# A change to a kernel

A Trainium2 kernel in Tile. Each change is traced through the code before it is run; then its result is given, and at the end why.

## The inputs

From the reference program:

~~~python
D_MODEL = 1024
BATCH = 1
SEQ = 1024
DEPTH = 2
CTX_LEN = 256
GRID_W = 64
EPS = 1e-6
N_MOD = 6
HEAD_DIM = 64
ATTN_WIDTH = D_MODEL // 2
N_HEADS = ATTN_WIDTH // HEAD_DIM
N_KV_HEADS = 2
Q_PER_KV = N_HEADS // N_KV_HEADS
ROPE_THETA = 10000.0
ATTN_BLOCK = 128
SSD_WIDTH = D_MODEL - ATTN_WIDTH
SSD_HEAD_DIM = 64
SSD_HEADS = SSD_WIDTH // SSD_HEAD_DIM
SSD_GROUPS = 2
HEADS_PER_GROUP = SSD_HEADS // SSD_GROUPS
D_STATE = 128
CONV_WIDTH = 5
SSD_CHUNK = 128
D_FF = -(-8 * D_MODEL // (3 * 256)) * 256
Q_DIM = N_HEADS * HEAD_DIM
KV_DIM = N_KV_HEADS * HEAD_DIM
BC_DIM = SSD_GROUPS * D_STATE
XBC_DIM = SSD_WIDTH + 2 * BC_DIM
IN_DIM = Q_DIM + 2 * KV_DIM + SSD_WIDTH + XBC_DIM + SSD_HEADS
IN_SPLITS = (Q_DIM, Q_DIM + KV_DIM, Q_DIM + 2 * KV_DIM, Q_DIM + 2 * KV_DIM + SSD_WIDTH,
             Q_DIM + 2 * KV_DIM + SSD_WIDTH + XBC_DIM)
kernel_name = 'hybrid_attn_ssd_dit_trunk'
_drawn_inputs = setup_inputs
def setup_inputs(seed: int = 0) -> dict:
    key = jax.random.key(seed)
    ks = jax.random.split(key, 24)
    f32 = jnp.float32
    L = DEPTH
    def nrm(k, shape, scale):
        return jax.random.normal(k, shape, f32) * scale
    def gain(k, shape):
        return 1.0 + 0.05 * jax.random.normal(k, shape, f32)
    dt0 = jnp.exp(jax.random.uniform(ks[14], (L, 2, SSD_HEADS), f32, math.log(1e-3), math.log(1e-1)))
    dt_bias = dt0 + jnp.log(-jnp.expm1(-dt0))
    a_log = jnp.log(jax.random.uniform(ks[15], (L, 2, SSD_HEADS), f32, 1.0, 16.0))
    nk = jax.random.split(ks[6], 4)
    return {
        'x': nrm(ks[0], (BATCH, SEQ, D_MODEL), 1.0),
        'c': nrm(ks[1], (BATCH, D_MODEL), 1.0),
        'ctx': nrm(ks[2], (BATCH, CTX_LEN, D_MODEL), 1.0),
        'c_ctx': nrm(ks[3], (D_MODEL,), 1.0),
        'w_mod': nrm(ks[4], (L, D_MODEL, N_MOD * D_MODEL), 0.5 * D_MODEL ** -0.5),
        'b_mod': nrm(ks[5], (L, N_MOD * D_MODEL), 0.02),
        'norm_mix_pre': gain(nk[0], (L, D_MODEL)),
        'norm_mix_post': gain(nk[1], (L, D_MODEL)),
        'norm_ffn_pre': gain(nk[2], (L, D_MODEL)),
        'norm_ffn_post': gain(nk[3], (L, D_MODEL)),
        'w_in': nrm(ks[10], (L, D_MODEL, IN_DIM), D_MODEL ** -0.5),
        'q_norm': gain(ks[11], (L, HEAD_DIM)),
        'k_norm': gain(ks[12], (L, HEAD_DIM)),
        'conv_w': nrm(ks[13], (L, CONV_WIDTH, XBC_DIM), CONV_WIDTH ** -0.5),
        'conv_b': nrm(ks[16], (L, XBC_DIM), 0.02),
        'dt_bias_fwd': dt_bias[:, 0],
        'dt_bias_bwd': dt_bias[:, 1],
        'a_log_fwd': a_log[:, 0],
        'a_log_bwd': a_log[:, 1],
        'd_skip': 1.0 + 0.1 * jax.random.normal(ks[17], (L, SSD_HEADS), f32),
        'ssd_norm': gain(ks[18], (L, SSD_WIDTH)),
        'w_out': nrm(ks[19], (L, D_MODEL, D_MODEL), D_MODEL ** -0.5),
        'w_gate': nrm(ks[20], (L, D_MODEL, D_FF), D_MODEL ** -0.5),
        'w_up': nrm(ks[21], (L, D_MODEL, D_FF), D_MODEL ** -0.5),
        'w_down': nrm(ks[22], (L, D_FF, D_MODEL), D_FF ** -0.5),
    }
def setup_inputs(seed=0):
    import zlib
    import numpy as np
    out = dict(_drawn_inputs(seed))
    spreads = {}
    factors = {'ctx': 5.034,
     'norm_ffn_post': 2.768,
     'q_norm': 8.0,
     'k_norm': 8.0,
     'conv_b': 5.386,
     'd_skip': 3.893,
     'ssd_norm': 2.801}
    for name, (base, spread) in spreads.items():
        noise = np.random.default_rng([zlib.crc32(name.encode()), seed]).standard_normal(out[name].shape)
        drawn = base * np.exp(spread * noise) if base else spread * noise
        out[name] = jnp.asarray(drawn.astype(out[name].dtype))
    for name, factor in factors.items():
        out[name] = (out[name] * factor).astype(out[name].dtype)
    return out
~~~

## The kernel

This version passes the check below. Parts that the changes do not touch are left out, as marked.

~~~python
import itertools
from contextlib import ExitStack
import numpy as np
import concourse.bass as bass
import concourse.bacc as bacc
import concourse.tile as tile
from concourse import mybir
F32 = mybir.dt.float32
F32R = mybir.dt.float32r
AF = mybir.ActivationFunctionType
ALU = mybir.AluOpType
AX = mybir.AxisListType
PSUM = bass.MemoryType.PSUM
DRAM = bass.MemoryType.DRAM
P = 128
D = 1024
KT = D // P
CTX = 256
LAT = 1024
TOK = CTX + LAT
NT = TOK // P
NCT = CTX // P
DEPTH = 2
NH = 8
HD = 64
DFF = 2816
NFF = DFF // P
EPS = 1e-6
ROWW = CTX + LAT + 6
XW = D
# ... lines 31 to 47 left out
class Trunk:
    def __init__(self, nc, tc, es, I, out):
        self.nc, self.tc, self.es, self.I, self.out = nc, tc, es, I, out
        pool = lambda name, **kw: es.enter_context(tc.tile_pool(name=name, reuse_waits="tile", **kw))
# ... lines 52 to 58 left out
        self.psm = es.enter_context(tc.tile_pool(name="psm", bufs=1, space=PSUM, reuse_waits="tile"))
        self.grp = pool("grow", bufs=1)
        self.dr = es.enter_context(tc.tile_pool(name="dr", bufs=1, space=DRAM))
        c = self.cst.tile([P, 6 * P + 2 * NT], F32, name="cst_all")
# ... lines 63 to 65 left out
        self.pick = self.cst.tile([64, 2 * NT], F32R, name="pick")
        nc.vector.tensor_copy(self.pick, c[0:64, 6 * P:6 * P + 2 * NT])
        ir = self.cst.tile([P, P], F32R, name="ident_r")
        nc.vector.tensor_copy(ir, self.ident)
        self.ident_r = ir
        self.junk = self.cst.tile([P, 512], F32, name="junk")
        self.mhalf = self.cst.tile([P, 16], F32, name="mhalf")
        nc.gpsimd.memset(self.mhalf, -0.5)
        d = lambda name, shape: self.dr.tile(shape, F32, name=name)
        self.mod_d = [d(f"mod{l}", [2, 6 * D]) for l in range(DEPTH)]
        self.x_d = [d(f"xs{i}", [TOK, D]) for i in range(2 * DEPTH)]
# ... lines 77 to 79 left out
        self.k_d = [d(f"k{l}", [P, 2, TOK]) for l in range(DEPTH)]
        self.v_d = [d(f"v{l}", [NT, P, 256]) for l in range(DEPTH)]
        self.ea_d = [d(f"ea{l}", [2, NT, 8, P]) for l in range(DEPTH)]
        self.h_d = [d(f"hs{l}", [NT, P, 2, 512]) for l in range(DEPTH)]
        self.mix_d = [d(f"mix{l}", [NT, P, 1024]) for l in range(DEPTH)]
        self.cols = {}
    def psw(self):
        return self.psm.tile([P, 512], F32, tag="w", bufs=5, name="ps_w")
    def pss(self):
        return self.psm.tile([P, 512], F32, tag="s", bufs=3, name="ps_s")
    def x(self, dt=F32, n=D):
        t = self.xp.tile([P, XW], F32, tag="x", name="xt")
        return t[:, :n] if dt is F32 else t[:, :n].bitcast(dt)
    def s2(self, dt=F32, n=512):
        t = self.s2p.tile([P, 512], F32, tag="s2", name="s2t")
        return t[:, :n] if dt is F32 else t[:, :n].bitcast(dt)
    def split(self, hi, lo, src, eng=None):
        self.nc.scalar.copy(hi, src)
        (eng or self.nc.vector).tensor_tensor(lo, src, hi.bitcast(F32), op=ALU.subtract)
    RING = 5
    def unit(self, parts, shape, dst=None, eng=None):
        nc = self.nc
        n = int(np.prod(shape))
        r = self.raw.tile([P, 1024], F32, tag="raw", name="raw_t")
        rv = r[:, :n].rearrange("p (a b) -> p a b", a=shape[0])
        for sl, ap in parts:
            nc.sync.dma_start(rv[:, :, sl], ap)
        w = dst if dst is not None else self.wr.tile([P, 2, 1024], F32R, tag="w", name="w_t")
        self.split(w[:, 0, :n], w[:, 1, :n], r[:, :n], eng)
        return w[:, :, :n].rearrange("p s (a b) -> p s a b", a=shape[0])
    def plan(self):
        I = self.I
        seq = []
        kp = lambda w, a, b: w[:, a:b].rearrange("(k p) n -> p k n", p=P)
        def chunk(l, name, c0, n, extra=None):
            w = I["w_in"][l]
            for i in range(KT // 2):
                rows = w[i * 2 * P:(i + 1) * 2 * P]
                parts = [(slice(0, n), kp(rows, c0, c0 + n))]
                m = n
                if extra:
                    parts.append((slice(n, n + extra[1]), kp(rows, extra[0], extra[0] + extra[1])))
                    m = n + extra[1]
                seq.append(((l, name, i), parts, (2, m)))
        for l in range(DEPTH):
            for ct in range(8):
                c0 = 1280 + ct * P
                seq.append(((l, "xbc", ct), [(slice(0, P), kp(I["w_in"][l], c0, c0 + P))], (KT, P)))
            chunk(l, "kv", 512, 256, (2304, 8))
            chunk(l, "q", 0, 512)
            chunk(l, "z", 768, 512)
            for kt in range(self.RING):
                seq.append(((l, "o", kt), [(slice(0, 1024), I["w_out"][l][kt * P:(kt + 1) * P, :].unsqueeze(1))], (1, 1024)))
            for grp in range(2 if l == 0 else 1):
                order = [("g", 0), ("u", 0), ("d", 0)]
                for ff in range(1, NFF):
                    order += [("g", ff), ("u", ff), ("d", ff)]
                for kind, ff in order:
                    if kind == "d":
                        seq.append(((l, kind, grp, ff), [(slice(0, 1024), I["w_down"][l][ff * P:(ff + 1) * P, :].unsqueeze(1))], (1, 1024)))
                    else:
                        w = I["w_gate" if kind == "g" else "w_up"][l]
                        seq.append(((l, kind, grp, ff), [(slice(0, P), kp(w, ff * P, (ff + 1) * P))], (KT, P)))
        self.seq, self.nemit, self.freed, self.U = seq, 0, set(), {}
    def pump(self):
        while self.nemit < len(self.seq):
            i = self.nemit
            if i >= self.RING and self.seq[i - self.RING][0] not in self.freed:
                return
            key, parts, shape = self.seq[i]
            self.U[key] = self.unit(parts, shape, None, None if key[1] in "zo" else self.nc.gpsimd)
            self.nemit += 1
    def free(self, *key):
        self.freed.add(key)
        del self.U[key]
        self.pump()
    def mm3(self, out, st, mv, first, last):
        mm = self.nc.tensor.matmul
        mm(out, st[0], mv[0], start=first, stop=False)
        mm(out, st[0], mv[1], start=False, stop=False)
        mm(out, st[1], mv[0], start=False, stop=last)
    def rstd(self, ss, n, w=1):
        nc = self.nc
        r = self.sm.tile([P, 16], F32, tag="rstd", name="rstd_t")[:, :w]
        nc.gpsimd.tensor_scalar(r, ss, 1.0 / n, EPS, op0=ALU.mult, op1=ALU.add)
        nc.gpsimd.tensor_tensor(r, r, self.mhalf[:, :w], op=ALU.pow)
        return r
    def row_rstd(self, parts, n):
        nc = self.nc
        ss = self.sm.tile([P, 4], F32, tag="ss", name="ss_t")
        for i, a in enumerate(parts):
            nc.scalar.activation(self.junk[:, :a.shape[-1]], a, AF.Square, accum_out=ss[:, i:i + 1])
        if len(parts) == 2:
            nc.gpsimd.tensor_tensor(ss[:, 2:3], ss[:, 0:1], ss[:, 1:2], op=ALU.add)
            return self.rstd(ss[:, 2:3], n)
        return self.rstd(ss[:, 0:1], n)
    def silu_c(self):
        nc = self.nc
        ps = self.psw
        c16 = self.cst.tile([16, P], F32, name="c16")
        nc.sync.dma_start(c16[0:8], self.I["c"].rearrange("o (k p) -> (o k) p", p=P))
        nc.sync.dma_start(c16[8:16], self.I["c_ctx"].rearrange("(k p) -> k p", p=P))
        nc.scalar.activation(c16, c16, AF.Silu)
        t = ps()
        nc.tensor.transpose(t[:, 0:16], c16, self.ident[:16, :16])
        self.cT = self.cst.tile([P, KT, 32], F32, name="cT")
        nc.vector.memset(self.cT, 0.0)
        nc.vector.tensor_copy(self.cT[:, :, 0:2], t[:, 0:16].rearrange("p (v k) -> p k v", v=2))
    def mod_section(self, l, sec, tiles, ps):
        nc = self.nc
        acc = ps()
        for kt in range(KT):
            r = tiles(kt)
            for j in range(4):
                nc.tensor.matmul(acc[32 * j:32 * j + 32, 0:256], self.cT[:, kt, :], r[:, j * 256:(j + 1) * 256], start=kt == 0,
                                 stop=kt == KT - 1, tile_position=(0, 32 * j))
            if kt < KT - 1:
                yield
        bm = self.s2(n=256)
        nc.gpsimd.memset(bm, 0.0)
        for j in range(4):
            c0 = sec * D + j * 256
            nc.sync.dma_start(bm[32 * j:32 * j + 2], self.I["b_mod"][l:l + 1, c0:c0 + 256].broadcast_to([2, 256]))
        nc.vector.tensor_tensor(bm, bm, acc[:, 0:256], op=ALU.add)
        for j in range(4):
            nc.sync.dma_start(self.mod_d[l][:, sec * D + j * 256:sec * D + (j + 1) * 256], bm[32 * j:32 * j + 2])
        yield
    def mod_src(self, l, sec, kt):
        return self.I["w_mod"][l, kt * P:(kt + 1) * P, sec * D:(sec + 1) * D]
    def mod_stream(self, l, secs, ps):
        for sec in secs:
            def tiles(kt):
                r = self.raw.tile([P, 1024], F32, tag="raw", name="raw_m")
                self.nc.sync.dma_start(r, self.mod_src(l, sec, kt))
                return r
            yield from self.mod_section(l, sec, tiles, ps)
    def mod_first(self):
        st = {}
        for sec, tag in ((0, "hb"), (1, "ha")):
            st[sec] = self.big.tile([P, KT, 1024], F32, tag=tag, name="mod_st")
            for kt in range(KT):
                self.nc.sync.dma_start(st[sec][:, kt], self.mod_src(0, sec, kt))
        for sec in range(2):
            for _ in self.mod_section(0, sec, lambda kt: st[sec][:, kt], self.psw):
                pass
    def mod_cols(self, l, which):
        nc = self.nc
        ps = self.psw
        s0 = 3 * which
        rows = self.s2(n=P)
# ... lines 230 to 237 left out
        cc = self.cst.tile([P, 40], F32, name=f"cols{l}{which}")
# ... lines 239 to 243 left out
    def pre_scale(self, xs):
        for a in xs:
            r = self.row_rstd([a[:, 0:512], a[:, 512:1024]], D)
            self.nc.gpsimd.tensor_scalar(a, a, r, 1.0, op0=ALU.mult, op1=ALU.mult)
    def pre_flip(self, xs, span, i, l, which):
        nc = self.nc
        ps = self.psw
        cc = self.cols[l, which]
        n = len(xs) * P
# ... lines 253 to 255 left out
        dst = self.hT[nm]
        for k2 in range(0, KT, 2):
            t = ps()
            h = self.s2()
            for k in range(2):
                kt = k2 + k
                for j, a in enumerate(xs):
                    nc.tensor.transpose(t[:, k * n + j * P:k * n + (j + 1) * P], a[:, kt * P:(kt + 1) * P], self.ident)
            for k in range(2):
                kt = k2 + k
                nc.scalar.activation(h[:, k * n:(k + 1) * n], t[:, k * n:(k + 1) * n], AF.Identity,
                                     bias=cc[:, 8 * v + kt:8 * v + kt + 1], scale=cc[:, 16 + 8 * v + kt:17 + 8 * v + kt])
            hv = h[:, 0:2 * n].rearrange("p (k n) -> p k n", k=2)
            hi = dst[:, k2:k2 + 2, 0, col0:col0 + n]
            nc.gpsimd.tensor_scalar(hi, hv, 1.0, 1.0, op0=ALU.mult, op1=ALU.mult)
            nc.vector.tensor_tensor(dst[:, k2:k2 + 2, 1, col0:col0 + n], hv, hi.bitcast(F32), op=ALU.subtract)
    def x_src(self, i, t):
        if i < 0:
            return self.I["ctx"][0, t * P:(t + 1) * P, :] if t < NCT else self.I["x"][0, (t - NCT) * P:(t - NCT + 1) * P, :]
        return self.x_d[i][t * P:(t + 1) * P, :]
    def hT_alloc(self, which):
        n = CTX if which == "hc" else 512
        return self.big.tile([P, KT, 2, n], F32R, tag=which, name=which)
    def hslice(self, t):
        if t < 2:
            return self.hT["hc"], t * P
        if t < 6:
            return self.hT["ha"], (t - 2) * P
        return self.hT["hb"], (t - 6) * P
    SPANS = (("hc", 0, 256), ("ha", 256, 512), ("hb", 768, 512))
    def w_tok(self, l, name, m, tiles, proc, filler=None):
        tail = None
        for t in tiles:
            h, o = self.hslice(t)
            p = self.pss()
            for kt in range(KT):
                u = self.U[l, name, kt // 2]
                self.mm3(p[:, :m], (h[:, kt, 0, o:o + P], h[:, kt, 1, o:o + P]), (u[:, 0, kt % 2], u[:, 1, kt % 2]),
                         kt == 0, kt == KT - 1)
                if t == tiles[-1] and kt % 2:
                    self.free(l, name, kt // 2)
            nxt = proc(t, p)
# ... lines 298 to 304 left out
    def xbc(self, l, filler=None, before=()):
        nc, tc = self.nc, self.tc
        ps = self.psw
        cw = self.cst.tile([P, 8, 6], F32, name=f"convw{l}")
        rows = self.s2(n=P)
# ... lines 310 to 314 left out
        def rowbuf():
            row = self.convp.tile([P, ROWW], F32, tag="row", name="row")
            nc.gpsimd.memset(row[:, 0:2], 0.0)
            nc.gpsimd.memset(row[:, 258:260], 0.0)
            nc.gpsimd.memset(row[:, ROWW - 2:ROWW], 0.0)
            return row
        def mm(ct, row, span):
            nm, t0, n = span
            h = self.hT[nm]
            u = self.U[l, "xbc", ct]
            p = self.pss()
            for kt in range(KT):
                self.mm3(p[:, :n], (u[:, 0, kt], u[:, 1, kt]), (h[:, kt, 0, :], h[:, kt, 1, :]), kt == 0, kt == KT - 1)
            o = 2 if nm == "hc" else t0 + 4
            nc.scalar.copy(row[:, o:o + n], p[:, :n])
        def conv_part(ct, row, o0, n):
            acc = self.x(n=n)
            nc.scalar.activation(acc, row[:, o0 + 2:o0 + 2 + n], AF.Identity, bias=cw[:, ct, 5:6], scale=cw[:, ct, 2:3])
            for k in (0, 1, 3, 4):
                nc.vector.scalar_tensor_tensor(acc, row[:, o0 + k:o0 + k + n], cw[:, ct, k:k + 1], acc, op0=ALU.mult, op1=ALU.add)
            nc.scalar.activation(acc, acc, AF.Silu)
            runs = [(0, 0, CTX), (258, CTX, 512)] if o0 == 0 else [(0, o0 - 2, n)]
            for at, t0, m in runs:
                if ct >= 4:
                    nc.scalar.dma_start(self.bc_d[l][ct - 4, :, t0:t0 + m], acc[:, at:at + m])
                if ct < 6:
                    p = ps()
                    for j in range(0, m, P):
                        nc.tensor.transpose(p[:, j:j + P], acc[:, at + j:at + j + P], self.ident)
                    o = self.s2(n=m)
                    nc.scalar.copy(o, p[:, :m])
                    nc.scalar.dma_start(self.xtok_d[l][t0:t0 + m, ct * P:(ct + 1) * P].rearrange("(t p) n -> p t n", p=P),
                                        o.rearrange("p (t n) -> p t n", n=P))
        def conv(ct, row, ctx):
            conv_part(ct, row, *((0, 770) if ctx else (258, 512)))
            conv_part(ct, row, 770, 512)
        with tc.tile_pool(name=f"conv{l}", bufs=4, reuse_waits="tile") as self.convp:
            rows = [rowbuf() for ct in range(4)]
            before = dict(before)
            for span in self.SPANS:
                for f in before.get(span, ()):
                    f()
                for ct in range(4):
                    mm(ct, rows[ct], span)
                    if span is self.SPANS[-1]:
                        self.free(l, "xbc", ct)
            for ct in range(4, 8):
                conv(ct - 4, rows[ct - 4], True)
                rows.append(rowbuf())
                for span in self.SPANS:
                    if ct < 6 or l == 0 or span[0] != "hc":
                        mm(ct, rows[ct], span)
                    if filler:
                        filler()
                self.free(l, "xbc", ct)
            for ct in range(4, 8):
                conv(ct, rows[ct], ct < 6 or l == 0)
    def rope_tab(self, tab, wname, l):
        nc = self.nc
        tv = tab.rearrange("p (t n) -> p t n", n=2 * HD)
        nc.sync.dma_start(tv, self.I["rope"].rearrange("(t p) n -> p t n", p=P))
        nc.gpsimd.tensor_tensor(tv, tv, self.qkw[l, wname].unsqueeze(1).broadcast_to([P, NT - NCT, 2 * HD]), op=ALU.mult)
        return tv
    def qk(self, l, t, p, nh, wname, tab, qn, b):
# ... lines 379 to 383 left out
        ss = self.sm.tile([P, 8], F32, tag="ss8", name="ss8")[:, :nh]
# ... lines 385 to 401 left out
    def kv_proc(self, l, t, p, tab):
# ... lines 403 to 413 left out
        def tail():
            pt = self.psw()
            for g in range(2):
                nc.tensor.transpose(pt[:, g * P:(g + 1) * P].bitcast(F32R), ks[:, g].rearrange("p c d -> p (c d)"), self.ident_r)
            ko = xk[:, 512:768]
            nc.scalar.copy(ko, pt[:, 0:256])
            nc.scalar.dma_start(self.k_d[l][:, :, t * P:(t + 1) * P], ko.bitcast(F32).rearrange("p (g n) -> p g n", g=2))
        return tail
    def q_proc(self, l, t, p, tab):
# ... lines 423 to 426 left out
        def tail():
            o = self.x(F32R)
            for g in range(2):
                pt = self.psw()
                for h in range(4):
                    nc.tensor.transpose(pt[:, h * P:(h + 1) * P].bitcast(F32R), st[:, 4 * g + h].rearrange("p c d -> p (c d)"), self.ident_r)
                nc.scalar.copy(o[:, g * 512:(g + 1) * 512], pt)
            nc.scalar.dma_start(self.q_d[l][t], o.bitcast(F32))
        return tail
    def load_qkw(self, l):
        nc = self.nc
        self.qkw = getattr(self, "qkw", {})
        for nm in ("q_norm", "k_norm"):
            w = self.cst.tile([P, 2 * HD], F32, tag=nm, name=f"{nm}{l}")
            a = self.I[nm][l:l + 1, :]
            nc.sync.dma_start(w[:, 0:64], a.broadcast_to([P, 64]))
            nc.sync.dma_start(w[:, 64:96], a[:, 32:64].broadcast_to([P, 32]))
            nc.sync.dma_start(w[:, 96:128], a[:, 0:32].broadcast_to([P, 32]))
            self.qkw[l, nm] = w
    def ssd_prep(self, l, kv):
        nc = self.nc
        ps = self.psw
        n = NT * 8
        bias = self.sm.tile([P, 16], F32, tag="dtb", bufs=2, name="dtbias")
        A = self.sm.tile([P, 16], F32, tag="dtA", bufs=2, name="dtA")
        self.dsk = kv.tile([P, 8], F32, name="dsk")
# ... lines 453 to 458 left out
        dt = self.dt = kv.tile([P, 2, NT, 8], F32, name="dt")
        dtf = dt[:].rearrange("p d t h -> p (d t h)")
        bb = lambda a, d: a[:, 8 * d:8 * d + 8].unsqueeze(1).broadcast_to([P, NT, 8])
        v4 = lambda a: a.rearrange("p (d t h) -> p d t h", d=2, h=8)
        for d in range(2):
            nc.vector.tensor_tensor(dt[:, d], self.dt_raw[:], bb(bias, d), op=ALU.add)
        nc.vector.scalar_tensor_tensor(u, dtf, -1.0, dtf, op0=ALU.mult, op1=ALU.max)
        nc.scalar.activation(u, u, AF.Exp, scale=-1.0)
        nc.vector.tensor_scalar(v, u, 2.0, None, op0=ALU.add)
        nc.vector.reciprocal(v, v)
        nc.vector.tensor_tensor(u, u, v, op=ALU.mult)
        nc.vector.tensor_tensor(v, u, u, op=ALU.mult)
        nc.vector.tensor_scalar(w, v, 1.0 / 17.0, 1.0 / 15.0, op0=ALU.mult, op1=ALU.add)
        for m in (13.0, 11.0, 9.0, 7.0, 5.0, 3.0, 1.0):
            nc.vector.tensor_tensor(w, w, v, op=ALU.mult)
            nc.vector.tensor_scalar(w, w, 1.0 / m, None, op0=ALU.add)
        nc.vector.scalar_tensor_tensor(w, u, 2.0, w, op0=ALU.mult, op1=ALU.mult)
        nc.vector.scalar_tensor_tensor(dtf, dtf, 0.0, w, op0=ALU.max, op1=ALU.add)
        for d in range(2):
            nc.vector.scalar_tensor_tensor(v4(u)[:, d], dt[:, d], -1.0, bb(A, d), op0=ALU.mult, op1=ALU.mult)
        ex = self.ex = kv.tile([P, 3, 2, NT, 8], F32, name="ex")
# ... lines 480 to 496 left out
        nc.gpsimd.memset(er[0:64], 0.0)
        nc.sync.dma_start(er[0:2 * NT], self.ea_d[l].rearrange("d t h p -> (d t) (h p)"))
        self.eaT = kv.tile([64, 1024], F32R, name="eaT")
        nc.scalar.copy(self.eaT, er[0:64])
        nc.vector.tensor_tensor(self.eaT[32:32 + 2 * NT], er[0:2 * NT], self.eaT[0:2 * NT].bitcast(F32), op=ALU.subtract)
    ORDER = (tuple(range(NT)), (1, 0) + tuple(range(NT - 1, 1, -1)))
    def ssd_states(self, l):
        nc = self.nc
        hb8 = lambda a: a.unsqueeze(2).broadcast_to([P, 8, HD])
        v8 = lambda a: a.rearrange("p (h d) -> p h d", d=HD)
        need = lambda c: l == 0 or c >= NCT
        H = [None, None]
        zero = self.s2()
        nc.gpsimd.memset(zero, 0.0)
        for d in range(2):
            c0 = self.ORDER[d][0]
            if need(c0):
                nc.scalar.dma_start(self.h_d[l][c0, :, d], zero)
        for k in range(NT - 1):
            for d in range(2):
                c, cn = self.ORDER[d][k], self.ORDER[d][k + 1]
                xb = self.x(n=768)
                nc.sync.dma_start(xb, self.xtok_d[l][c * P:(c + 1) * P, :])
                nc.vector.tensor_tensor(v8(xb[:, 0:512]), v8(xb[:, 0:512]), hb8(self.ex[:, 1, d, c]), op=ALU.mult)
                p = self.psw()
                for g in range(2):
                    nc.tensor.matmul(p[:, g * 256:(g + 1) * 256], xb[:, 512 + g * P:512 + (g + 1) * P], xb[:, g * 256:(g + 1) * 256],
                                     start=True, stop=True)
                nxt = self.s2()
                if H[d] is None:
                    nc.scalar.copy(nxt, p)
                else:
                    nc.gpsimd.tensor_tensor(v8(nxt), v8(H[d]), hb8(self.ex[:, 2, d, c]), op=ALU.mult)
                    nc.vector.tensor_tensor(nxt, nxt, p, op=ALU.add)
                H[d] = nxt
                if need(cn):
                    nc.scalar.dma_start(self.h_d[l][cn, :, d], nxt)
            yield
    def ssd(self, l, lp):
        nc = self.nc
        hb8 = lambda a: a.unsqueeze(2).broadcast_to([P, 8, HD])
        v8 = lambda a: a.rearrange("p (h d) -> p h d", d=HD)
        nrm = self.grp.tile([P, D], F32, tag="grow", name="ssd_nrm")[:, 0:512]
        nc.sync.dma_start(nrm, self.I["ssd_norm"][l:l + 1, :].broadcast_to([P, 512]))
        def decays(c):
            L = [lp.tile([P, 1024], F32, tag="L", bufs=4, name="ssd_L") for d in range(2)]
            for d in range(2):
                nc.gpsimd.affine_select(L[d].rearrange("p (h n) -> p h n", h=8), self.dt[:, d, c].unsqueeze(2).broadcast_to([P, 8, P]),
                                        pattern=[[0, 8], [1, P]], compare_op=ALU.is_equal, fill=0.0, base=0, channel_multiplier=-1)
                i = d * NT + c
                for h in range(2):
                    ea = self.pss()
# ... lines 549 to 555 left out
        def chunk(c, W):
# ... lines 557 to 561 left out
            nc.sync.dma_start(hin, self.h_d[l][c])
            pg = self.psw()
            for g in range(2):
                nc.tensor.matmul(pg[:, g * P:(g + 1) * P], bc[:, g], bc[:, 2 + g], start=True, stop=True)
            pi = [self.psw(), self.psw()]
            for d in range(2):
                for g in range(2):
                    nc.tensor.matmul(pi[d][:, g * 256:(g + 1) * 256], bc[:, 2 + g], hin[:, d, g * 256:(g + 1) * 256], start=True, stop=True)
            v4 = lambda a: a.rearrange("p (g h n) -> p g h n", g=2, h=4)
            nc.vector.tensor_tensor(v4(W), v4(W), pg[:, 0:256].rearrange("p (g n) -> p g n", g=2).unsqueeze(2).broadcast_to([P, 2, 4, P]),
                                    op=ALU.mult)
            py = self.psw()
            for h in range(8):
                nc.tensor.matmul(py[:, h * HD:(h + 1) * HD], W[:, h * P:(h + 1) * P], xt[:, h * HD:(h + 1) * HD], start=True, stop=True)
# ... lines 576 to 579 left out
        def finish(c, py, y, y2, xt):
# ... lines 581 to 587 left out
            nc.vector.scalar_tensor_tensor(y, y, r, nrm, op0=ALU.mult, op1=ALU.mult)
            pt = self.psw()
            for k in range(4):
                nc.tensor.transpose(pt[:, k * P:(k + 1) * P], y[:, k * P:(k + 1) * P], self.ident)
            m = self.x(F32R).rearrange("p (k s n) -> p k s n", k=4, s=2)
            self.split(m[:, :, 0], m[:, :, 1], pt.rearrange("p (k n) -> p k n", k=4))
            nc.scalar.dma_start(self.mix_d[l][c].rearrange("p (k s n) -> p k s n", k=4, s=2), m.bitcast(F32))
        cs = list(range(0 if l == 0 else NCT, NT))
        zs, mid = {}, {}
        def gate(t, p):
            zs[t] = self.s2()
            nc.scalar.activation(zs[t], p, AF.Silu)
        Ws = {cs[0]: decays(cs[0])}
        def steps():
            for i in range(len(cs) + 1):
                if i + 1 < len(cs):
                    Ws[cs[i + 1]] = decays(cs[i + 1])
                if i < len(cs):
                    mid[i] = chunk(cs[i], Ws.pop(cs[i]))
                if i:
                    finish(cs[i - 1], *mid.pop(i - 1))
                yield
        return gate, steps()
    def gate_row(self, l, sec, wname, v):
        nc = self.nc
        g = self.grp.tile([P, D], F32, tag="grow", name="gate_row")
        w = self.x()
        nc.sync.dma_start(g, self.mod_d[l][v:v + 1, sec * D:(sec + 1) * D].broadcast_to([P, D]))
        nc.sync.dma_start(w, self.I[wname][l:l + 1, :].broadcast_to([P, D]))
        nc.gpsimd.tensor_tensor(g, g, w, op=ALU.mult)
        return g
    def postnorm(self, halves, acc, t, grow, src, dst, pool_add=False):
        nc = self.nc
        r = self.row_rstd(halves, D)
        xt = self.x()
        nc.sync.dma_start(xt, self.x_src(src, t))
        for i in range(2):
            s = slice(i * 512, (i + 1) * 512)
            nc.vector.scalar_tensor_tensor(acc[:, s], halves[i], r, grow[:, s], op0=ALU.mult, op1=ALU.mult)
        (nc.gpsimd if pool_add else nc.vector).tensor_tensor(xt, xt, acc, op=ALU.add)
        nc.scalar.dma_start(dst, xt)
        return xt
    def attention(self, l, atp, filler=None, early=None):
        nc = self.nc
        ha = self.big.tile([P, 8192], F32, tag="ha", name="att_a")
        hb = self.big.tile([P, 8192], F32R, tag="hb", name="att_b")
        hc = self.big.tile([P, 4096], F32R, tag="hc", name="att_c")
        pbuf = [ha[:, i * TOK:(i + 1) * TOK] for i in range(6)]
        kst = hc[:, 0:2 * TOK].rearrange("p (g n) -> p g n", g=2)
        vst = atp.tile([P, NT, 2, P], F32R, name="vst")
        nc.gpsimd.dma_start(kst, self.k_d[l])
        nc.gpsimd.dma_start(vst.rearrange("p t g n -> p t (g n)"), self.v_d[l].rearrange("t p n -> p t n"))
        ptb = [hc[:, 3072:4096]] + [atp.tile([P, 1024], F32R, name=f"att_pt{i}") for i in range(2)]
        ptb = [a.rearrange("p (s n) -> p s n", s=2) for a in ptb]
        mxa = [hb[:, 6144 + i * 1024:7168 + i * 1024].rearrange("p (k s n) -> p k s n", k=4, s=2) for i in range(2)]
        count = {"p": 0, "t": 0}
        w = self.I["w_out"][l]
        wo = [self.U[l, "o", kt] for kt in range(self.RING)]
        for kt in range(self.RING, KT):
            i = kt - self.RING
            dst = hb[:, i * 2048:(i + 1) * 2048].rearrange("p (s n) -> p s n", s=2)
            wo.append(self.unit([(slice(0, 1024), w[kt * P:(kt + 1) * P, :].unsqueeze(1))], (1, 1024), dst))
        tiles = list(range(0 if l == 0 else NCT, NT))
        units = [(t, g, hp) for t in tiles for g in range(2) for hp in range(2)]
        qs, prs, lat = {}, {}, {}
        def load_q(t):
            qs[t] = []
            for c in range(2):
                q = self.x(F32R).rearrange("p (h n) -> p h n", h=NH)
                src = self.q_d[l][t, 64 * c:64 * c + 64].rearrange("p (h n) -> p h n", h=NH)
                for r in range(2):
                    nc.gpsimd.dma_start(q[64 * r:64 * r + 64], src)
                qs[t].append(q)
        def scores(u):
            t, g, hp = u
            nk = (NCT if t < NCT else NT) * P
            if t not in qs:
                load_q(t)
            pr = []
            for h in range(2):
                hd = 4 * g + 2 * hp + h
                pb = pbuf[count["p"] % 6][:, :nk]
                count["p"] += 1
                st = self.sm.tile([P, 8], F32, tag="att", bufs=12, name="att_st")
                n = 0
                for j in range(0, nk, 512):
                    m = min(512, nk - j)
                    s = self.pss()
                    for c in range(2):
                        nc.tensor.matmul(s[:, :m], qs[t][c][:, hd], kst[:, g, j:j + m], start=c == 0, stop=c == 1)
                    nc.vector.tensor_scalar(pb[:, j:j + m], s[:, :m], -0.125, None, op0=ALU.mult, op1=ALU.min, accum_out=st[:, n:n + 1])
                    n += 1
                nmx = st[:, 0:1]
                if n > 1:
                    nmx = st[:, 3:4]
                    nc.vector.tensor_reduce(nmx, st[:, 0:n], axis=AX.X, op=ALU.min)
                nc.scalar.activation(pb, pb, AF.Exp, bias=nmx, scale=-1.0, accum_out=st[:, 4:5])
                nc.vector.reciprocal(st[:, 5:6], st[:, 4:5])
                nc.gpsimd.tensor_scalar(pb, pb, st[:, 5:6], 1.0, op0=ALU.mult, op1=ALU.mult)
                pr.append(pb)
            prs[u] = pr
        def values(u):
            t, g, hp = u
            nk = NCT if t < NCT else NT
            pr = prs.pop(u)
            av = self.psw()[:, 0:256]
            for k2 in range(0, nk, 2):
                tp = self.psw()
                for k in range(2):
                    for h in range(2):
                        nc.tensor.transpose(tp[:, (2 * k + h) * P:(2 * k + h + 1) * P], pr[h][:, (k2 + k) * P:(k2 + k + 1) * P], self.ident)
                pt = ptb[count["t"] % 3]
                count["t"] += 1
                self.split(pt[:, 0], pt[:, 1], tp)
                for k in range(2):
                    for c in range(2):
                        kt = k2 + k
                        nc.tensor.matmul(av, vst[:, kt, g], pt[:, c, k * 256:(k + 1) * 256], start=kt == 0 and c == 0,
                                         stop=kt == nk - 1 and c == 1)
            lo = self.s2(n=256)
            nc.scalar.copy(lo[0:64], av[64:128])
            o = self.s2(n=P)
            for r in range(2):
                nc.vector.tensor_tensor(o[64 * r:64 * r + 64], av[0:64, r * P:(r + 1) * P], lo[0:64, r * P:(r + 1) * P], op=ALU.add)
            ma = mxa[t % 2]
            self.split(ma[:, 2 * g + hp, 0], ma[:, 2 * g + hp, 1], o)
        grow = {}
        def oproj(t):
            v = 1 if t < NCT else 0
            if v not in grow:
                grow[v] = self.gate_row(l, 2, "norm_mix_post", v)
            ms = self.x(F32R).rearrange("p (k s n) -> p k s n", k=4, s=2)
            nc.gpsimd.dma_start(ms, self.mix_d[l][t].rearrange("p (k s n) -> p k s n", k=4, s=2))
            halves = [self.psw(), self.psw()]
            one = lambda n, kt: self.mm3(halves[n], *([(a[:, 0], a[:, 1]) for a in (
                mxa[t % 2][:, kt] if kt < 4 else ms[:, kt - 4], wo[kt][:, :, 0, n * 512:(n + 1) * 512])]), kt == 0, kt == KT - 1)
            if t == tiles[-1]:
                for kt in range(KT):
                    for n in range(2):
                        one(n, kt)
                    if kt < self.RING:
                        self.free(l, "o", kt)
            else:
                for n in range(2):
                    for kt in range(KT):
                        one(n, kt)
            self.postnorm(halves, self.x(), t, grow[v], 2 * l - 1, self.x_d[2 * l][t * P:(t + 1) * P, :])
        scores(units[0])
        for i, u in enumerate(units):
            if i + 1 < len(units):
                scores(units[i + 1])
            if early and i == len(units) - 1:
                early(0)
            values(u)
            if filler:
                filler()
            if i % 4 == 3 and i > 3:
                oproj(tiles[i // 4 - 1])
        if early:
            early(1)
        oproj(tiles[-1])
        if early:
            early(2)
    def pre_load(self, span, i, src):
        t = span[1] // P + 2 * i
        xs = [self.x(), self.x()]
        for j in range(2):
            self.nc.sync.dma_start(xs[j], self.x_src(src, t + j))
        return xs
    def pre_pair(self, span, i, src, l, which):
        xs = self.pre_load(span, i, src)
        self.pre_scale(xs)
        return lambda: self.pre_flip(xs, span, i, l, which)
    def ffn(self, l, grp, spans, acc, filler=None, done=None, hook=None):
        nc = self.nc
        hid = {}
        LAST = NFF - 2
        def gateup(ff, hook=None):
            us = {kind: self.U[l, kind, grp, ff] for kind in "gu"}
            for i, (nm, t0, n) in enumerate(spans):
                if i and hook:
                    hook()
                h = self.hT[nm]
                ps = {}
                for kind in "gu":
                    u = us[kind]
                    p = ps[kind] = self.psw()
                    for kt in range(KT):
                        self.mm3(p[:, :n], (u[:, 0, kt], u[:, 1, kt]), (h[:, kt, 0, :], h[:, kt, 1, :]), kt == 0, kt == KT - 1)
                    if i == len(spans) - 1:
                        self.free(l, kind, grp, ff)
                s = self.s2(n=n)
                nc.scalar.activation(s, ps["g"][:, :n], AF.Silu)
                nc.vector.tensor_tensor(s, s, ps["u"][:, :n], op=ALU.mult)
                hd = self.x(F32R, n=2 * n).rearrange("p (s n) -> p s n", s=2)
                self.split(hd[:, 0], hd[:, 1], s)
                hid[ff, nm] = hd
        def down(ffs):
            us = [self.U[l, "d", grp, ff] for ff in ffs]
            for nm, t0, n in spans:
                hds = [hid.pop((ff, nm)) for ff in ffs]
                for o in range(0, n, P):
                    t = (t0 + o) // P
                    for c in range(2):
                        s = slice(c * 512, (c + 1) * 512)
                        p = self.pss()
                        for i, (u, hd) in enumerate(zip(us, hds)):
                            self.mm3(p, (hd[:, 0, o:o + P], hd[:, 1, o:o + P]), (u[:, 0, 0, s], u[:, 1, 0, s]), i == 0, i == len(ffs) - 1)
                        if ffs[0] == 0:
                            nc.scalar.copy(acc[t][:, s], p)
                        else:
                            nc.vector.tensor_tensor(acc[t][:, s], acc[t][:, s], p, op=ALU.add)
                    if done and ffs[0] == LAST:
                        done(t)
            for ff in ffs:
                self.free(l, "d", grp, ff)
        fill = (lambda: next(filler, None)) if filler else lambda: None
        gateup(0, hook)
        fill()
# ... lines 807 to 812 left out
        down([LAST, LAST + 1])
    def finish(self, l, t, acc, pool_add=False):
        v = 1 if t < NCT else 0
        if self.fgrow[0] != (l, v):
            self.fgrow = ((l, v), self.gate_row(l, 5, "norm_ffn_post", v))
        a = acc[t]
        dst = self.x_d[1][t * P:(t + 1) * P, :] if l == 0 else self.out[0, (t - NCT) * P:(t - NCT + 1) * P, :]
        return self.postnorm([a[:, 0:512], a[:, 512:1024]], a, t, self.fgrow[1], 2 * l, dst, pool_add)
def emit(nc, tc, I, out, dump=None):
    with ExitStack() as es:
        k = Trunk(nc, tc, es, I, out)
        k.hT, k.fgrow = {}, (None, None)
        k.plan()
        SC, SA, SB = k.SPANS
        tiles = list(range(NT))
        step = lambda g: lambda *a: next(g, None)
        k.silu_c()
        k.mod_first()
# ... lines 831 to 835 left out
        k.pre_pair(SA, 1, -1, 0, 0)()
        late = {SB: [lambda i=i: k.pre_pair(SB, i, -1, 0, 0)() for i in range(2)]}
        def drain(*gs):
            for g in gs:
                for _ in g:
                    pass
        for l in range(DEPTH):
            ms = k.mod_stream(0, (2, 3, 4), k.psw) if l == 0 else iter(())
            k.load_qkw(l)
            k.xbc(l, step(ms), late)
            with tc.tile_pool(name=f"kv{l}", bufs=1, reuse_waits="tile") as kv:
                k.dt_raw = k.cst.tile([P, NT, 8], F32, tag="dt_raw", name="dt_raw")
                qt = tiles if l == 0 else tiles[NCT:]
                tab = k.rope_tab(k.x(), "k_norm", l)
                k.w_tok(l, "kv", 264, tiles, lambda t, p: k.kv_proc(l, t, p, tab), step(ms))
                k.ssd_prep(l, kv)
                tabq = k.rope_tab(kv.tile([P, 1024], F32, tag="L", bufs=4, name="rope_q"), "q_norm", l)
                st = k.ssd_states(l)
                k.w_tok(l, "q", 512, qt, lambda t, p: k.q_proc(l, t, p, tabq), lambda: (next(ms, None), next(st, None)))
                drain(ms, st)
                gate, ss = k.ssd(l, kv)
                k.w_tok(l, "z", 512, qt, gate, step(ss))
                drain(ss)
                k.mod_cols(l, 1)
            with tc.tile_pool(name=f"att{l}", bufs=1, reuse_waits="tile") as atp:
                fl = {}
                def early(stage):
                    if stage == 0:
                        fl[0] = k.pre_pair(SC if l == 0 else SA, 0, 2 * l, l, 1)
                    elif stage == 1:
                        if l == 0:
                            drain(m1)
                            k.mod_cols(1, 0)
                        fl[0]()
                        fl[1] = k.pre_pair(SA, l, 2 * l, l, 1)
                    else:
                        fl[1]()
                if l == 0:
                    m1 = itertools.chain(k.mod_stream(0, (5,), k.pss), k.mod_stream(1, range(6), k.pss))
                    k.attention(l, atp, lambda: (next(m1, None), next(m1, None)), early)
                else:
                    k.attention(l, atp, None, early)
            if dump and dump(k, l):
                return
            with tc.tile_pool(name=f"acc{l}", bufs=1, reuse_waits="tile") as accp:
                A = lambda t, tag, n: accp.tile([P, D], F32, tag=tag, bufs=n, name="ffn_acc")
                if l == 0:
                    acc = {t: A(t, "acc", 6) for t in range(6)}
                    def fill_a():
                        for i in range(2):
                            for _ in range(5):
                                yield
                            f = k.pre_pair(SB, i, 0, 0, 1)
                            yield
                            f()
                    k.ffn(0, 0, (SC, SA), acc, fill_a(), hook=lambda: k.pre_pair(SA, 1, 0, 0, 1)())
                    accb = {}
                    def fill_b():
                        pairs = ((SC, 0), (SA, 0), (SA, 1))
                        xs = {}
                        for n, (span, i) in enumerate(pairs):
                            t = span[1] // P + 2 * i
                            xs[n] = [k.finish(0, t + j, acc) for j in range(2)]
                            if n == 1:
                                accb.update({t: A(t, "acc", 6) for t in range(6, 10)})
                            yield
                            if n:
                                k.pre_flip(xs.pop(n - 1), *pairs[n - 1], 1, 0)
                            k.pre_scale(xs[n])
                        yield
                        k.pre_flip(xs.pop(2), *pairs[2], 1, 0)
                    ys = {}
                    def done_b(t):
                        ys[t] = k.finish(0, t, accb)
                        if t % 2:
                            k.pre_scale([ys[t - 1], ys[t]])
                    k.ffn(0, 1, (SB,), accb, fill_b(), done_b)
                    late = {SB: [lambda i=i: k.pre_flip([ys[6 + 2 * i], ys[7 + 2 * i]], SB, i, 1, 0) for i in range(2)]}
                else:
                    hc = k.big.tile([P, 4096], F32, tag="hc", name="acc_c")
                    acc = {t: hc[:, (t - 2) * D:(t - 1) * D] if t < 6 else A(t, "acc", 4) for t in range(NCT, NT)}
                    sb = [k.pre_pair(SB, 0, 2, 1, 1)]
                    def hook():
                        sb[0]()
                        k.pre_pair(SB, 1, 2, 1, 1)()
                    k.ffn(1, 0, (SA, SB), acc, None, lambda t: k.finish(1, t, acc, t % 2 == 1), hook)
NAMES = ["x", "c", "ctx", "c_ctx", "w_mod", "b_mod", "norm_mix_pre", "norm_mix_post", "norm_ffn_pre", "norm_ffn_post",
         "w_in", "q_norm", "k_norm", "conv_w", "conv_b", "dt_bias_fwd", "dt_bias_bwd", "a_log_fwd", "a_log_bwd", "d_skip",
         "ssd_norm", "w_out", "w_gate", "w_up", "w_down"]
def kernel(**inputs):
# ... lines 926 to 932 left out
    for name, a in arrays.items():
        I[name[3:]] = nc.dram_tensor(name, a.shape, mybir.dt.from_np(a.dtype), kind="ExternalInput").ap()
    out = nc.dram_tensor("out_x", (1, LAT, D), F32, kind="ExternalOutput").ap()
# ... lines 936 to 940 left out
~~~

## The check

Each version is built for the chip and then run in the instruction-level simulator with its race detector on. The run must end, and the outputs must be finite and agree with the reference within bounds. A version can fail by a data race, a semaphore race, a deadlock, NaN or inf, wrong values, a read of memory that it has not written, or a refusal by the build. The simulator fills memory that was never written with NaN and refuses most reads of bytes that still belong to an earlier tile. Tile gives a tile its slot at its first write; tiles of one tag take their slots in the order in which the code first writes them, while other ready work may be reordered; a deadlock over slots is found when the kernel is built. The race detector takes semaphore waits and drains, with what follows from them, as order. Queue order serves between TensorE's matmuls and transposes, except in the row-tile case below; on another engine it does not order a compute instruction's write after an earlier compute instruction's read, whatever the distance. It also counts as data races, when nothing orders them, two engines on one PSUM bank and 32-partition quadrant, reads included; two matmuls from different row tiles of one tiling mode into one bank and quadrant; and two Pool instructions in which different Q7 cores both read or both write the same 16 partitions, the cores being counted from each operand's start partition. A wait on an engine's compute instruction covers its earlier compute instructions. Most reads of SBUF or PSUM bytes last written under another tensor's name are refused, padding included.

## Change 1, to the kernel above

~~~diff
--- before.py
+++ after.py
@@ -686,12 +686,14 @@
                 nc.gpsimd.tensor_scalar(pb, pb, st[:, 5:6], 1.0, op0=ALU.mult, op1=ALU.mult)
                 pr.append(pb)
             prs[u] = pr
-        def values(u):
+        def values(u, op):
             t, g, hp = u
             nk = NCT if t < NCT else NT
             pr = prs.pop(u)
             av = self.psw()[:, 0:256]
             for k2 in range(0, nk, 2):
+                if k2 == 4 or nk < NT:
+                    next(op, None)
                 tp = self.psw()
                 for k in range(2):
                     for h in range(2):
@@ -718,34 +720,51 @@
                 grow[v] = self.gate_row(l, 2, "norm_mix_post", v)
             ms = self.x(F32R).rearrange("p (k s n) -> p k s n", k=4, s=2)
             nc.gpsimd.dma_start(ms, self.mix_d[l][t].rearrange("p (k s n) -> p k s n", k=4, s=2))
-            halves = [self.psw(), self.psw()]
-            one = lambda n, kt: self.mm3(halves[n], *([(a[:, 0], a[:, 1]) for a in (
-                mxa[t % 2][:, kt] if kt < 4 else ms[:, kt - 4], wo[kt][:, :, 0, n * 512:(n + 1) * 512])]), kt == 0, kt == KT - 1)
+            acc = self.x()
+            def one(p, n, kt):
+                m = mxa[t % 2][:, kt] if kt < 4 else ms[:, kt - 4]
+                u = wo[kt][:, :, 0, n * 512:(n + 1) * 512]
+                self.mm3(p, (m[:, 0], m[:, 1]), (u[:, 0], u[:, 1]), kt == 0, kt == KT - 1)
+            def post(halves):
+                self.postnorm(halves, acc, t, grow[v], 2 * l - 1, self.x_d[2 * l][t * P:(t + 1) * P, :])
             if t == tiles[-1]:
+                halves = [self.psw(), self.psw()]
                 for kt in range(KT):
                     for n in range(2):
-                        one(n, kt)
+                        one(halves[n], n, kt)
                     if kt < self.RING:
                         self.free(l, "o", kt)
-            else:
-                for n in range(2):
-                    for kt in range(KT):
-                        one(n, kt)
-            self.postnorm(halves, self.x(), t, grow[v], 2 * l - 1, self.x_d[2 * l][t * P:(t + 1) * P, :])
+                post(halves)
+                return
+            halves = []
+            for n in range(2):
+                p = self.psw()
+                for kt in range(KT):
+                    one(p, n, kt)
+                    if kt % 4 == 3:
+                        if kt == KT - 1:
+                            halves.append(acc[:, n * 512:(n + 1) * 512])
+                            nc.scalar.copy(halves[n], p)
+                            if n:
+                                post(halves)
+                        yield
         scores(units[0])
+        op = iter(())
         for i, u in enumerate(units):
             if i + 1 < len(units):
                 scores(units[i + 1])
             if early and i == len(units) - 1:
                 early(0)
-            values(u)
+            if i % 4 == 0 and i:
+                assert next(op, None) is None
+                op = oproj(tiles[i // 4 - 1])
+            values(u, op)
             if filler:
                 filler()
-            if i % 4 == 3 and i > 3:
-                oproj(tiles[i // 4 - 1])
         if early:
             early(1)
-        oproj(tiles[-1])
+        for _ in oproj(tiles[-1]):
+            pass
         if early:
             early(2)
     def pre_load(self, span, i, src):
~~~

### Trace

1. The diff, hunk by hunk.
   - `values(u, op)` gains a `next(op, None)`, run at `k2 == 4`, or on every trip when `nk < NT`. It touches PSUM tag "w".
   - `oproj` becomes a generator. `acc = self.x()` is named early. `one` takes the PSUM tile as an argument. Each 512-column half is one "w" tile, copied by ScalarE into `acc`, with a `yield` after every fourth `kt`. `post` wraps `postnorm`.
   - The last tile keeps two PSUM halves and then returns.
   - The unit loop creates `op` at `i % 4 == 0 and i`, asserts on the old one, and exhausts `oproj(tiles[-1])` by a `for`.

2. Does every slice of work get emitted? A tile has four units (2 g, 2 hp). With `nk = NT = 10`, `k2` runs 0, 2, 4, 6, 8 and one `next` is made. With `nk = NCT = 2`, only `k2 = 0` runs, which also gives one `next`. That is four per tile.
   - The generator yields at (n=0, kt=3), (0,7), (1,3), (1,7). The fourth `next` therefore runs kt 4..7 of n=1, the copy and `post` before yielding. Four calls emit everything.

3. Does the assert fire or skip work? At i=4, `op` is `iter(())`, so the default None returns. At i=8 the generator resumes after its last yield, both loops end, and None returns. The last generator, made at i=36 for l=0 and i=28 for l=1, is left suspended with nothing unissued. The assert is harmless.

4. Are the tile indices right? For l=0, i=4 gives `tiles[0]`=0, i=8 gives tile 1, i=36 gives tile 8, and tile 9 follows the loop. For l=1, i=4 gives tile 2, i=28 gives tile 8, and tile 9 is last. Each tile runs once.

5. Could `mxa` be overwritten while the split projection reads it? `oproj(0)` reads `mxa[0]` during i=4..7, while `values` of tile 1 writes `mxa[1]`. `mxa[0]` is next written by tile 2 at the end of `values(8)`; the last read was emitted at i=7. The four writes for tile 0 were emitted at i=0..3, before the first read. All are regions of `att_b`, so Tile's tracked WAR and RAW edges order them.

6. Does the longer-held "w" tile starve the five slots? Take i=6 through i=7 for tile 0's second half (its first half runs i=4 to i=5 alike).
   - In `values(5)`, `next` emits n=0 kt 4..7 and the copy, so p0 retires.
   - In `values(6)`, the first "w" writes are tp(k2=0), av, tp(k2=2), then p1, tp4, tp6, tp8. In `values(7)` they are the rest of p1, tp0, av.
   - Long-held at once: p1, av(6) until its `lo` copy and two adds, and av(7). That is three, which leaves two slots for tp tiles. A tp is released once the split's ScalarE copy and VectorE subtract have read it, and neither depends on p1.
   - p1's first four matmuls need only `mxa` and `wo`; the later four need `ms`, whose DMA needs no "w" slot. No cycle follows. A strict rotation is not in play either: av followed by five tp tiles would already collide on five slots.
   - The filler in attention is `m1`, which uses `k.pss`, so it adds no "w" tile. `mod_cols` is reached only at `early(1)`, after the unit loop.

7. Does opening p while other matmuls start disturb its accumulation? `start` is true only for kt=0. The Trainium skill's PSUM page says `first_mm` clears bits in the output's own 2 KiB bank, and a [128,512] F32 tile is exactly one bank. Transposes and av matmuls go to other live "w" tiles, score matmuls to "s" tiles, so p's bits survive the yield. The filler's column-tile matmuls also have their own "s" bank.

8. Is the new PSUM read ordered against TensorE? `nc.scalar.copy(halves[n], p)` follows kt=7 in code and reads the same tile, so Tile adds the RAW wait. The slot's next writer waits for the copy through the release. ScalarE reading PSUM and writing F32 to SBUF is legal, and both shapes are [128,512].

9. Is `acc` read before it is written? `halves[0]` is columns 0..511, copied at the second call; `halves[1]` is columns 512..1023, copied at the fourth, immediately before `post`.
   - `row_rstd` squares each half on ScalarE. `scalar_tensor_tensor(acc[:, s], halves[i], r, grow[:, s], ...)` then has output equal to its first input elementwise, with identical patterns.
   - Both tensor inputs start at partition 0, so no different-quadrant pair arises. It runs after both squares because `r` depends on them, and the WAR is tracked too. `tensor_tensor(xt, xt, acc)` reads the result.

10. Is there an "x" slot cycle? The bufs count is in left-out lines. Near i=7 the first writes run: ms (i=4), acc (i=5), the two q tiles of tile 2 (scores at i=7), xt (in `post`). The earlier q pair is done after `scores(units[7])`, emitted at i=6.
    - At its narrowest, ms, acc and two q tiles hold four. ms is read last by n=1 kt=7, before `xt` is needed, so q, q, acc, xt is again four. The old order also needed q, q, acc, xt.
    - At i=39, `early(0)` puts two xs tiles in place of the q pair, giving the same four. On the `gate_row` call, w replaces acc and ends at the multiply.
    - The FFN takes as many: `down([LAST, LAST + 1])` takes four hd tiles over two spans. So the pool has at least four.

11. Does `grow` (tag "grow", bufs=1) get replaced too early? For l=0 the v=0 row is first written in `oproj(2)`, first called at i=12. Tile 1's `post` reads the v=1 row at i=11. The release precedes the new write, and `v` is local to each generator.

12. DRAM order: `early(0)` reads rows of tiles 0 and 1 (l=0) or 2 and 3 (l=1) of `x_d[2 * l]`. Their `post` calls were emitted at i=7 and i=11 in either layer. `early(1)` reads tiles 2, 3 or 4, 5, also emitted by then. Tile 9's branch keeps its `free` calls after the matmuls of each kt, and the `for` runs it fully although it never yields.

13. Weighing: the arithmetic is unchanged, apart from an exact F32 move through SBUF. The riskiest new access is the "w" tile kept open across a yield. It closes with one `next` per unit completing a half within two units, with tag "w" bufs=5 leaving tp slots. No fault was followed to a failure, so a pass is forecast; the unseen "x" count leaves a small remainder for deadlock.

Verdict before the run: it passes the check (chance of passing: 90 in 100).

### Result

The version passed the check.

## Why change 1 passed

A near version produced NaN or inf:

~~~text
NonfiniteError: xs0_95 has 131072 nan elements, 100%
~~~

From that version to this one:

~~~diff
--- before.py
+++ after.py
@@ -693,5 +693,5 @@
             av = self.psw()[:, 0:256]
             for k2 in range(0, nk, 2):
-                if k2 == 4 and nk == NT:
+                if k2 == 4 or nk < NT:
                     next(op, None)
                 tp = self.psw()
@@ -757,4 +757,5 @@
                 early(0)
             if i % 4 == 0 and i:
+                assert next(op, None) is None
                 op = oproj(tiles[i // 4 - 1])
             values(u, op)
~~~

The easiest place to break is the call count: `oproj` is now a generator, so its work exists only if `next` is called four times before `op` is replaced. Tile 0's generator is made at i=4 and advanced during units 4..7, which belong to tile 1. That is a context tile, so `nk` is 2 and `for k2 in range(0, nk, 2)` runs only `k2 = 0`; `k2 == 4` never occurs. The `nk < NT` half of the condition supplies the one call per unit: four calls, reaching `post` at i=7.

In the near version the condition was `k2 == 4 and nk == NT`. Units 4..7 made no call, and at i=8 `op` became `oproj(tiles[1])`, so tile 0's projection and its store were never emitted. Rows 0..127 of `x_d[0]`, named `xs0`, stayed unwritten: 128 × 1024 = 131072 elements, the message's count, 100% probably meaning the piece read. The likely first reader is `early(0)`, whose `pre_pair(SC, 0, ...)` loads tile 0. Tile 1 escaped, since its generator runs during tile 2's full-length units; layer 1 has no context tiles. The rule comes from the code (a Python generator emits only when advanced) and from the check's NaN fill.

On a chip. No chip run of this version is shown, and a pass in the simulator leaves that open.

The trace in hindsight. Step 2 decided it: it counted one `next` per unit for both values of `nk`, four per tile, and matched them to four yields. Step 6 has a false walk: for tile 0 it lists "tp(k2=0), av, tp(k2=2), then p1, tp4, tp6, tp8" in `values(6)`. Unit 6 belongs to tile 1, so `k2` takes only 0, and `next` precedes the only tp: p1, tp0, av. The listed order fits full-length units such as i=10. Its release argument still holds. Its aside on strict rotation is false too: `av` is first written after the first tp, so four tp tiles follow it in a full unit, not five, and without p1 those would not collide on five slots. Step 5 puts the last read of `mxa[0]` at i=7, but kt 4..7 read `ms`, so that read is emitted at i=6; the order it argues still holds. Step 10 rested on the unprinted "x" buffer count; the pass settles that the build found no slot deadlock there. The pass also settles the slot doubt over the "w" tile kept across a yield.

To carry over. When a block of emission becomes a generator advanced from another loop, count the advances on every trip length of that loop, the shortest included, against the yields before the generator is replaced.
